# A change to a kernel

A Trainium2 kernel in raw Bass. Each change is traced through the code before it is run; then its result is given, and at the end why.

## The inputs

From the reference program:

~~~python
D_MODEL = 2048
BATCH = 1
SEQ = 256
DEPTH = 1
CHUNK = 64
EPS = 1e-6
MIX_WIDTH = D_MODEL
SSD_HEAD_DIM = 64
SSD_INNER = MIX_WIDTH // 2
SSD_HEADS = SSD_INNER // SSD_HEAD_DIM
SSD_GROUPS = 2
SSD_STATE = 128
SSD_CONV = 4
SSD_CONV_DIM = SSD_INNER + 2 * SSD_GROUPS * SSD_STATE
FOX_HEAD_DIM = 64
FOX_INNER = MIX_WIDTH - SSD_INNER
FOX_HEADS = FOX_INNER // FOX_HEAD_DIM
Q_BLOCK = 128
PEER_HEADS = 8
PEER_N_KEYS = 128
PEER_N_EXPERTS = PEER_N_KEYS * PEER_N_KEYS
PEER_KEY_DIM = 256
PEER_TOPK = 16
PEER_TOKEN_BLOCK = 128
IN_SPLITS = (SSD_INNER, SSD_CONV_DIM, SSD_HEADS, FOX_INNER, FOX_INNER, FOX_INNER, FOX_HEADS)
IN_PROJ_DIM = sum(IN_SPLITS)
N_MEM = 256
HEAD_DIM = 128
N_ATTN_HEADS = 8
ATTN_WIDTH = N_ATTN_HEADS * HEAD_DIM
CONV_CH = D_MODEL // 2
MIX_WIDTH_2 = ATTN_WIDTH + CONV_CH
IN_WIDTH = 3 * ATTN_WIDTH + 2 * CONV_CH
CONV_K = 31
MOBA_BLOCK = 256
MOBA_TOPK = 3
Q_CHUNK = 64
N_BUCKETS = 32
MAX_DISTANCE = 2048
N_CROSS_HEADS = 4
CROSS_HEAD_DIM = 128
def setup_inputs(seed=0):
    out = dict(first_inputs(seed))
    for name, value in second_inputs(seed + 1).items():
        if name != "x":
            out[name + "_2"] = value
    return out
def setup_inputs(seed=0):
    import zlib
    import numpy as np
    out = dict(_drawn_inputs(seed))
    spreads = {}
    factors = {'g_mix_2': 5.426,
     'conv_b_2': 3.152,
     'conv_ln_g_2': 5.822,
     'conv_ln_b_2': 6.466,
     'g_cross_2': 8.0,
     'g_mem_2': 8.0,
     'g_mlp_2': 9.465,
     'g_final_2': 7.911}
    for name, (base, spread) in spreads.items():
        noise = np.random.default_rng([zlib.crc32(name.encode()), seed]).standard_normal(out[name].shape)
        drawn = base * np.exp(spread * noise) if base else spread * noise
        out[name] = __import__('jax').numpy.asarray(drawn.astype(out[name].dtype))
    for name, factor in factors.items():
        out[name] = (out[name] * factor).astype(out[name].dtype)
    return out
~~~

## The kernel

This version passes the check below. Parts that the changes do not touch are left out, as marked.

~~~python
import numpy as np
import concourse.bass as bass
from concourse import mybir
from concourse.alu_op_type import AluOpType as ALU
from contextlib import ExitStack
F32 = mybir.dt.float32
F32R = mybir.dt.float32r
U32 = mybir.dt.uint32
ACT = mybir.ActivationFunctionType
AX = mybir.AxisListType
P = 128
D = 2048
T = 256
TT = T // P
KT = D // P
# ... lines 16 to 19 left out
NEG = -3.0e38
SSD_INNER, SSD_HEADS, SSD_CONV, XBC_TILES, Z_TILES = 1024, 16, 4, 12, 8
# ... lines 22 to 29 stand in the diff
BUCKETS, REL = 32, 2 * T - 1
FF_ROUNDS = 4
PEER_ROUNDS = 8
STREAM = [("xbc", "F", 12), ("v1", "R", 8), ("z", "F", 8), ("qk1", "F", 16), ("out1", "R", 16), ("wq", "F", 16)]
STREAM += [("u0", "F", 16), ("u1", "F", 16), ("e0", "F", 16), ("e1", "F", 16)]
for _r in range(2, PEER_ROUNDS):
# ... lines 36 to 38 left out
for _r in range(FF_ROUNDS):
# ... lines 40 to 44 left out
for _name, _kind, _n in STREAM:
# ... lines 46 to 64 left out
class Steps:
    def __init__(self, eng, sem):
        self.eng, self.sem, self.n, self.loops = eng, sem, 0, []
# ... lines 68 to 72 left out
    def do(self, inst):
        self.did(inst)
        self.wait()
    def enter(self, var, per):
        self.loops.append((var, per, self.n))
    def leave(self, times):
        _, per, first = self.loops.pop()
# ... lines 80 to 89 left out
def build(nc, x_in, mem_in, stream, cols_in, consts_in, rows_in, wide_in, wdtf_in, keys_in,
          rel_in, onehot_in, u_rows, v_rows, out):
    ctx = ExitStack()
    with ctx:
        base = [-(-nc.sbuf_base // 32) * 32]
        def at(name, shape, dt, offset):
            return nc.alloc_sbuf_tensor_at(name, shape, dt, offset=offset)
        def sb(name, shape, dt=F32):
            size = int(np.prod(shape[1:])) * 4
            t = at(name, shape, dt, base[0])
            base[0] += -(-size // 32) * 32
            return t
        def psum(name):
            return ctx.enter_context(nc.psum_tensor(name, [P, 512], F32))
        def sem(name):
            return ctx.enter_context(nc.semaphore(name))
# ... lines 106 to 113 left out
        a2 = [a2_both[:, :, h, :] for h in range(2)]
        x_at = base[0]
        x = sb("x", [P, TT, D])
        work_at = base[0]
        WORK = 47104
# ... lines 119 to 125 left out
        tmp = sb("tmp", [P, 4, T])
        sp = sb("sp", [P, 6, TT, 32])
        acum = sb("acum", [P, 4, SSD_HEADS])
        stat = sb("stat", [P, 16])
        pick_idx = sb("pick_idx", [G, PICKS], U32)
        pick_f = sb("pick_f", [G, PICKS])
# ... lines 132 to 138 stand in the diff
        root4 = sb("root4", [P, 4])
        eps_ms = sb("eps_ms", [P, TT])
        amax = sb("amax", [P, 4, TT])
        asum = sb("asum", [P, 4, TT])
        assert base[0] <= nc.sbuf_usable_end, (base[0], nc.sbuf_usable_end)
        def C(name, a=0, b=None):
            lo, hi = CONSTS[name]
            return consts[:, lo + a:(hi if b is None else lo + b)]
# ... lines 147 to 172 left out
        pk = work_at + 32768
# ... lines 174 to 180 left out
        picked = at("picked", [P, TT, 3, PICKS], F32, pk + 6656)
# ... lines 182 to 199 left out
        conv = at("conv", [P, CONV_TILES, T], F32, work_at)
        k2 = at("k2", [P, ATTN_HEADS, T], F32, work_at + 8192)
        v2 = at("v2", [P, TT, 1024], F32, work_at + 8192)
# ... lines 203 to 211 stand in the diff
        ckT = at("ckT", [P, 4, T], F32, work_at + 40960)
        cv = at("cv", [P, TT, 512], F32, work_at + 34816)
        junk_part = at("junk_part", [P, 512], F32, work_at + 45056)
        cqT = at("cqT", [P, 4, T], F32, work_at + 24576)
        norm = at("norm", [P, TT, D], F32, work_at)
        bank = [psum(f"bank{i}") for i in range(8)]
# ... lines 218 to 240 left out
        normed = sem("normed")
        tr_done = sem("tr_done")
        tmp_full = sem("tmp_full")
        tmp_split = sem("tmp_split")
# ... lines 245 to 279 left out
        s_wide = sem("s_wide")
# ... lines 281 to 291 left out
        g_write = [sem(f"g_write{i}") for i in range(2)]
        g_early = sem("g_early")
        g_full = [sem(f"g_full{i}") for i in range(4)]
        s_xd = sem("s_xd")
# ... lines 296 to 302 stand in the diff
        s_xm = sem("s_xm")
        sel_done = sem("sel_done")
        sel_added = sem("sel_added")
# ... lines 306 to 313 left out
        g_used = sem("g_used")
# ... lines 315 to 330 left out
        seg_raw = sem("seg_raw")
        s_mem = sem("s_mem")
# ... lines 333 to 338 stand in the diff
        NQ = {n: i for i, n in enumerate(NORMS)}
        SQ = {n: i for i, n in enumerate(n for n in NORMS if n not in ("ln2", "final"))}
        OUT1_FREE, DOWN_FREE = 4 * ROUND0["out1"] + 4, 4 * ROUND0[f"down{FF_ROUNDS - 1}"] + 4
        BUILDS = ["ln1", "ln2"] + [f"u{r}" for r in range(2, PEER_ROUNDS)] + ["gmem", "gmix", "gcross", "gmlp"]
        BUILDS += [f"up{r}" for r in range(FF_ROUNDS)]
        BQ = {n: 16 * i for i, n in enumerate(BUILDS)}
        TRQ = {n: 16 * i for i, n in enumerate(n for n in BUILDS if n[0] != "u")}
# ... lines 346 to 355 left out
        def e0_tile(half, k):
            return e0_both[:, half, k * T:k * T + TD]
        def e1_tile(half, k):
            at0 = k * T if half else E1_HI + k * TD
            return e1_both[:, at0:at0 + TD]
        def e1_pair(k):
            hi = e1_tile(0, k)
# ... lines 363 to 377 stand in the diff
                      pv=[(0, 0, 2 * P, 0), (1, 2 * P, P, P)], width=3 * P)
        FULL = dict(segs=[(0, 2 * P), (2 * P, 2 * P)], turns=[(0, 0), (2 * P, P), (P, 2 * P), (3 * P, 3 * P)],
                    pv=[(0, 0, 2 * P, 0), (1, 2 * P, 2 * P, 0)], width=4 * P)
        FOX = dict(CAUSAL, name="fox", heads=FOX_HEADS, d=64, masked=True, p=fox_p, slots=4, t=fox_t, t_slots=2,
                   s_banks=[4], o_banks=[7, 5], heads_out=2, dst=a2, kt=Z_TILES)
# ... lines 383 to 406 left out
        def _(sp_eng):
# ... lines 408 to 425 left out
        def _(pool):
# ... lines 427 to 445 left out
            for tt in range(TT):
                eng.wait_ge(sq_done, tt + 1)
                own.do(eng.tensor_scalar(stat[:, 4 + tt:5 + tt], stat[:, tt:tt + 1], 1.0 / D, EPS, ALU.mult, ALU.add))
                eng.tensor_tensor(stat[:, 2 + tt:3 + tt], stat[:, 4 + tt:5 + tt], stat[:, 12 + tt:13 + tt], ALU.pow).then_inc(rs_first, 1)
# ... lines 450 to 464 left out
            eng.tensor_tensor(stat[:, 2:4], stat[:, 4:6], stat[:, 12:14], ALU.pow).then_inc(rs_done, 1)
            eng.wait_ge(mm_done, UNIT0["wq"])
            eng.dma_start(keys[:, :, :], keys_in).then_inc(s_keys, 16)
# ... lines 468 to 479 stand in the diff
            def gather(n):
                src = u_rows if n < GJ else v_rows
                eng.indirect_dma_start(got[:, n % 2, :], None, src,
# ... lines 483 to 504 stand in the diff
                        if kind == "u" and k % 4 == 3 and r < PEER_ROUNDS - 1:
                            eng.wait_ge(g_used, 16 * r + k + 1)
                            load_gates(r + 1, k // 4)
                        n = JOB_AT.get((kind, r, k))
                        if n is not None and n + 2 < 2 * GJ:
                            eng.wait_ge(got_used, n + 1)
                            gather(n + 2)
# ... lines 512 to 520 stand in the diff
            eng.wait_ge(mm_done, UNIT0["vg"] + 1)
            eng.dma_start(rel_sb[:, :], rel_in).then_inc(s_rel, 16)
            eng.dma_start(oneh_sb[:, :], onehot_in).then_inc(s_rel, 16)
# ... lines 524 to 531 left out
            eng.dma_start(wide[:, :], wide_in[1:2, :].partition_broadcast(P)).then_inc(s_wide, 16)
            eng.wait_ge(fmean_done, 1)
            eng.tensor_tensor(stat[:, 2:4], stat[:, 4:6], stat[:, 12:14], ALU.pow).then_inc(rs_done, 1)
        @block.scalar
        def _(act):
            eng = nc.scalar
            def hi(landed, k):
                eng.wait_ge(raw_full[k % RAW], landed)
                eng.activation(w_hi[k % SPLIT][:, :], raw[:, k % RAW, :], ACT.Copy).then_inc(hi_done, 1)
# ... lines 541 to 549 left out
            def ahead_rest(u):
                k = u + 2
                eng.wait_ge(mm_done, u + 1)
                eng.activation(w_hi[k % SPLIT][:, PART:UNIT], raw[:, k % RAW, PART:UNIT], ACT.Copy).then_inc(hi_done, 1)
# ... lines 554 to 569 left out
            def row_units(name, pairs, evict=None, last=False, r=None, skip=0):
# ... lines 571 to 577 left out
                if last:
                    for j in range(6):
# ... lines 580 to 586 stand in the diff
                for tt in range(TT):
                    square(name, src, tt)
            def scaled_tile(name, kt):
                eng.wait_ge(tr_done, TRQ[name] + kt + 1)
                eng.activation(BUILT[name][0][:, kt, :], bank[4 + kt % RING[name]][:, 0:T], ACT.Copy, scale=col(name, kt))\
                    .then_inc(tmp_full, 1)
# ... lines 593 to 598 left out
            def head_exp(a, i):
                h = HEAD0[a["name"]] + i
                eng.wait_ge(at_max, h + 1)
                for q, (c, n) in enumerate(a["segs"]):
                    dst = a["p"][:, i % a["slots"], c:c + n]
                    src = dst if a["masked"] else bank[a["s_banks"][i % 2]][:, c:c + n]
                    eng.activation(dst, src, ACT.Exp, bias=amax[:, i % 4, q:q + 1],
                                   scale=1.0 if a["masked"] else stat[:, 2 + q:3 + q],
                                   accum_out=asum[:, i % 4, q:q + 1]).then_inc(at_exp, 1)
            def head_copy(a, i):
# ... lines 609 to 612 left out
                eng.activation(a["t"][:, i % a["t_slots"], 0:a["width"]], bank[6][:, 0:a["width"]], ACT.Copy).then_inc(at_tc, 1)
            junk_early = at("junk_early", [P, D], F32, work_at + 36864)
            junk_late = at("junk_late", [P, D], F32, a2_at)
# ... lines 616 to 639 left out
            def mix_unit(s):
# ... lines 641 to 649 left out
                elif s < 32:
# ... lines 651 to 655 left out
                    for half in range(2):
                        rows64 = slice(64 * half, 64 * half + 64)
                        inst = eng.activation(qk_pad[rows64, t % 4, c + half, :], bank[s % 4][rows64, 0:T], ACT.Copy,
                                              scale=64 ** -0.5 if c == 0 else 1.0)
# ... lines 660 to 701 left out
            def norm_chunk(c):
                cs = slice(c * 512, c * 512 + 512)
                eng.activation(norm[:, 1, cs], x[:, 1, cs], ACT.Copy, scale=stat[:, 3:4]).then_inc(norm_act, 1)
            eng.wait_ge(rs_done, NQ["ln2"] + 1)
# ... lines 706 to 712 left out
            for s in range(WQ_STEPS):
                if s in KEYS_AT:
                    h = KEYS_AT[s]
                    eng.wait_ge(sk_done, h + 1)
                    for tt in range(TT):
                        eng.activation(s_sb[tt][:, 2 * h:2 * h + 2, :], bank[4 + h % 4][:, tt * T:tt * T + T]
                                       .rearrange("p (a n) -> p a n", a=2), ACT.Copy).then_inc(sk_copied, 1)
                if s < 16:
                    eng.wait_ge(mm_done, UNIT0["wq"] + s + 1)
                    eng.activation(qT[:, s, :], bank[s % 4][:, 0:T], ACT.Copy).then_inc(bank_free, 1)
# ... lines 723 to 728 stand in the diff
                eng.activation(sc[:, tt, :, :], sc[:, tt, :, :], ACT.Exp).then_inc(sm_act, 1)
            def evict_group(q):
                block, half = q // 4, (q // 4) % 2
                if q % 4 == 0 and block >= 2:
                    eng.wait_ge(g_write[half], 16 * (block // 2))
                eng.wait_ge(g_mm, 4 * q + 4)
                eng.activation(stage[:, half, :, 4 * (q % 4):4 * (q % 4) + 4].rearrange("p n t -> p t n"),
                               bank[4 + q % 4][:, :].rearrange("p (t n) -> p t n", t=4), ACT.Copy).then_inc(g_evict, 1)
                if q % 4 == 3:
                    eng.wait_ge(g_evict, q + 1)
                    eng.dma_start(gates_d[block, :, :], stage[:, half, :, :].rearrange("p n t -> p (n t)"))\
                        .then_inc(g_write[half], 16)
# ... lines 741 to 743 left out
            for k in range(16):
# ... lines 745 to 748 left out
                eng.activation(act1[:, k, 0:TD], bank[k % 4][:, 0:TD], ACT.Gelu).then_inc(bank_free, 1)
                ahead(u)
                for q in groups[4:]:
                    evict_group(q)
            for name in ("e0", "e1"):
# ... lines 754 to 759 stand in the diff
                    ahead_first(u)
                    eng.wait_ge(mm_done, u + 1)
                    eng.wait_ge(tmp_split, n - 3)
                    eng.activation(tmp[:, j, 0:TD], bank[j][:, TD:2 * TD], ACT.Copy).then_inc(pair_copied, 1)
                    if k < 15:
# ... lines 765 to 779 stand in the diff
                    ahead_first(UNIT0[f"e{r}"] + k)
# ... lines 781 to 787 stand in the diff
                    eng.activation(junk_part[:, :], src[:, tt, c * 512:c * 512 + 512], ACT.Square,
# ... lines 789 to 804 stand in the diff
            for j in range(8):
                if 3 <= j < 7:
                    for kt in range(4 * (j - 3), 4 * (j - 3) + 4):
                        scaled_tile("gmix", kt)
                eng.wait_ge(mm_done, UNIT0["ck"] + j + 1)
                if j < 4:
                    eng.activation(ckT[:, j, :], bank[j][:, 0:T], ACT.Copy).then_inc(bank_free, 1)
                ahead(UNIT0["ck"] + j)
            for tt in range(TT):
                eng.activation(cv[:, tt, :], bank[tt][:, :], ACT.Copy).then_inc(bank_free, 1 + 2 * tt)
            def mix2_unit(s):
# ... lines 816 to 818 left out
                if s < 16 and s % 2 == 0:
                    eng.activation(val[:, i, :], bank[s % 4][:, 0:T], ACT.Copy).then_inc(bank_free, 1)
# ... lines 821 to 824 left out
                elif s < 32 and s % 2 == 0:
                    eng.activation(q2[:, i, :], bank[s % 4][:, 0:T], ACT.Copy, scale=128 ** -0.5).then_inc(bank_free, 1)
                elif s < 32:
                    eng.activation(k2[:, i, :], bank[s % 4][:, 0:T], ACT.Copy).then_inc(bank_free, 1)
# ... lines 829 to 906 left out
        def _(dve):
# ... lines 908 to 920 left out
            def scaled_lo(name, kt):
                dst = BUILT[name]
                eng.wait_ge(tmp_full, BQ[name] + kt + 1)
                eng.scalar_tensor_tensor(dst[1][:, kt, :], bank[4 + kt % RING[name]][:, 0:T], col(name, kt),
                                         dst[0][:, kt, :].bitcast(F32), ALU.mult, ALU.subtract).then_inc(tmp_split, 1)
# ... lines 926 to 972 left out
            def normalise(name, src, dst, wide_n=None):
                eng.wait_ge(rs_done, NQ[name] + 1)
                if wide_n:
                    eng.wait_ge(s_wide, 16 * wide_n)
                for tt in range(TT):
                    if wide_n:
                        i = eng.scalar_tensor_tensor(dst[:, tt, :], src[:, tt, :], stat[:, 2 + tt:3 + tt], wide[:, :],
                                                     ALU.mult, ALU.mult)
                    else:
                        i = eng.tensor_scalar(dst[:, tt, :], src[:, tt, :], stat[:, 2 + tt:3 + tt], None, ALU.mult)
                    i.then_inc(fin if name == "final" else (resid if name == "lnf" else normed), 1)
# ... lines 984 to 1057 left out
            def convolve(n):
# ... lines 1059 to 1065 left out
                for d in (1, 2, 3):
                    inst = eng.scalar_tensor_tensor(t[:, d:T], inT[:, i, 0:T - d], w[3 - d], t[:, d:T], ALU.mult, ALU.add)
# ... lines 1068 to 1200 left out
            for s in range(2 * PEER_HEADS + 6):
# ... lines 1202 to 1209 left out
                    best8(k, (key_rows(one) if one is not None else []) + (pair_rows(two) if two is not None else []))
                if s < 16:
# ... lines 1212 to 1217 stand in the diff
                own.did(eng.tensor_copy(first[:, :], sc[:, tt, :, 0]))
                pf = pos[tt][:, :, :].rearrange("p h k -> p (h k)")
# ... lines 1220 to 1222 left out
                eng.tensor_tensor(sc[:, tt, :, :], sc[:, tt, :, :],
                                  first[:, :].unsqueeze(2).to_broadcast([P, PEER_HEADS, TOPK]),
                                  ALU.subtract).then_inc(sm_dve, 1)
# ... lines 1226 to 1271 left out
            def blocks(ap):
                return ap.rearrange("p (b t) -> p b t", t=TBLOCK)
            def weigh(tile, g, j):
                eng.tensor_tensor(blocks(tile), blocks(tile), gates_of(g, j), ALU.mult).then_inc(g_used, 1)
            def gated0(g):
                if g >= 2:
                    eng.wait_ge(g_full[g], 16)
# ... lines 1279 to 1285 stand in the diff
                own.wait()
                for n in range(4 * g, 4 * g + 4):
                    eng.tensor_tensor(e0_tile(1, n), act0[:, n, 0:TD], e0_tile(0, n).bitcast(F32), ALU.subtract)\
# ... lines 1289 to 1295 stand in the diff
                eng.wait_ge(g_used, 16 + k + 1)
                own.do(eng.tensor_copy(e1_tile(0, k), act1[:, k, 0:TD]))
                eng.tensor_tensor(e1_tile(1, k), act1[:, k, 0:TD], e1_tile(0, k).bitcast(F32), ALU.subtract)\
                    .then_inc(e1_ready, 1)
            def accumulate(r, k):
# ... lines 1301 to 1306 left out
                else:
                    own.do(eng.tensor_tensor(acc, bank[k % 4][:, 0:TD], acc, ALU.add))
                eng.tensor_tensor(acc, bank[k % 4][:, TD:2 * TD], acc, ALU.add).then_inc(bank_free, 1)
            def pair_add(r, k):
                n, j = 16 * (r - 2) + k + 1, k % 4
                eng.wait_ge(pair_copied, n)
# ... lines 1313 to 1346 stand in the diff
                    xs = xm[:, tt, c * 512:c * 512 + 512]
                    eng.tensor_tensor(xs, bank[6 + tt][:, :], xs, ALU.add).then_inc(acc_merged, 1)
            def widen(c):
                if c == 0:
                    eng.wait_ge(s_wide, 16)
                for tt in range(TT):
                    eng.wait_ge(xsq_done, 2 * c + tt + 1)
                    xs = xm[:, tt, c * 512:c * 512 + 512]
                    eng.tensor_tensor(xs, xs, wide_l[:, c * 512:c * 512 + 512], ALU.mult).then_inc(y_ready, 1)
            def means():
# ... lines 1357 to 1360 left out
                eng.scalar_tensor_tensor(mean4[:, 2:4], mean4[:, 0:2], EPS, mean4[:, 2:4], ALU.mult, ALU.add).then_inc(mean_done, 1)
            u1 = UNIT0["u1"]
            eng.wait_ge(g_early, TBLOCKS)
# ... lines 1364 to 1377 left out
            for r in range(2, PEER_ROUNDS):
                for k in range(16):
# ... lines 1380 to 1410 stand in the diff
                    merge((j - 6) // 4)
                if j in (7, 11, 15):
# ... lines 1413 to 1416 left out
            for j in range(8):
# ... lines 1418 to 1421 left out
                if j == 0:
                    eng.wait_ge(root_done, 1)
                    for tt in range(TT):
                        eng.tensor_scalar(norm[:, tt, :], xm[:, tt, :], root4[:, 2 + tt:3 + tt], None, ALU.mult).then_inc(normed, 1)
# ... lines 1426 to 1429 left out
            def tap(i, d):
                w = COLS["cw2"][0] + (CONV_K - 1 - d) * CONV_TILES + i
                w = cols[:, w:w + 1]
                if d == 0:
                    inst = eng.tensor_scalar(conv[:, i, :], val[:, i, :], w, col("cb2", i), ALU.mult, ALU.add)
                else:
                    eng.wait_ge(dve_own, tap_done[i])
                    inst = eng.scalar_tensor_tensor(conv[:, i, d:T], val[:, i, 0:T - d], w, conv[:, i, d:T], ALU.mult, ALU.add)
# ... lines 1438 to 1506 left out
            def square(r, n0):
                def extra(g, j):
                    eng.wait_ge(tmp_full, lin(n0 + j + 1, (r, RT), (g, 4)))
                    own.do(eng.tensor_tensor(tmp[:, j, :], tmp[:, j, :], bank[j][:, 0:T], ALU.add))
                    eng.sem_inc(bank_free, 1)
                    own.do(eng.scalar_tensor_tensor(tmp[:, j, :], tmp[:, j, :], 0.0, tmp[:, j, :], ALU.max, ALU.mult))
                    split(a2, None, tmp[:, j, :], tmp_split, ap=bass.ds(lin(j, (g, 4)), 1))
                return extra
# ... lines 1515 to 1543 left out
        def _(pe):
            eng = nc.tensor
            mm = nc.tensor.matmul
            def feature_unit(j, act_t, built=None, between=None, c0=0, c1=T, tile=None, ready=None):
# ... lines 1548 to 1550 left out
                for kt in range(KT):
# ... lines 1552 to 1558 left out
                    last = mm(o, lo[:, ks], tile(0, kt), start=False, stop=kt == KT - 1)
# ... lines 1560 to 1563 left out
            def paired_unit(j, both, built=None, between=None, c0=0, c1=T, tile=None, ready=None, part=False):
# ... lines 1565 to 1568 left out
                for kt in range(KT):
# ... lines 1570 to 1574 left out
                    pair, last = tile(kt), kt == KT - 1
                    if not last:
                        mm(o, hi[:, ks], pair, start=kt == 0, stop=False)
                    inst = mm(o2, lo[:, ks], pair[:, 0, :], start=False, stop=False, skip_group_check=True)
# ... lines 1579 to 1619 left out
            def turn_tile(name, src, kt):
                ring = RING[name]
                if kt >= ring:
                    eng.wait_ge(tmp_split, BQ[name] + kt - ring + 1)
                for tt in range(TT):
                    last = eng.transpose(bank[4 + kt % ring][:, tt * P:tt * P + P], src[:, tt, kt * P:kt * P + P], C("ident"))
                last.then_inc(tr_done, 1)
# ... lines 1627 to 1662 left out
            for kt in range(KT):
                for n, (w, h) in enumerate([(0, 0), (0, 1), (1, 0)]):
                    last = mm(bank[6][0:32, 0:T], wd[w][:, kt, :], a1[h][:, kt, :], start=kt == 0 and n == 0,
# ... lines 1666 to 1668 left out
            for tt in range(TT):
                last = eng.transpose(bank[7][:, 32 * tt:32 * tt + 32], dtf[:, tt * P:tt * P + P], C("ident")[0:32, 0:32])
# ... lines 1671 to 1685 left out
            def values_turn(n):
# ... lines 1687 to 1692 left out
                for i in range(4):
                    last = eng.transpose(bank[6 + n % 2][:, i * P:i * P + P], inT[:, half * 4 + i, tt * P:tt * P + P], C("ident"))
                last.then_inc(xs_done, 1)
            def arow(n):
# ... lines 1697 to 1700 left out
                for h in range(2):
                    for tt in range(TT):
                        last = mm(bank[4 + n % 2][:, h * T + tt * P:h * T + tt * P + P],
# ... lines 1704 to 1788 left out
                    turn_tile("ln2", norm, kt)
# ... lines 1790 to 1794 left out
            for s in range(WQ_STEPS):
                if s in KEYS_AT:
# ... lines 1797 to 1802 left out
                    for tt in range(TT):
                        for n in (2 * h, 2 * h + 1):
                            c = tt * T + (n % 2) * P
                            last = mm(bank[4 + h % 4][:, c:c + P], qT[:, n, tt * P:tt * P + P], keys[:, n, :],
# ... lines 1807 to 1813 left out
            def picks_turn():
                eng.wait_ge(picks_done, TT)
                for n in range(3):
                    for tt in range(TT):
                        o = bank[6 + n // 2][:, (n % 2) * T + tt * P:(n % 2) * T + tt * P + P]
                        last = eng.transpose(o, picked[:, tt, n, :], C("ident"))
                last.then_inc(pickT_psum, 1)
# ... lines 1821 to 1839 left out
            feature("e0", 16, None, unit=part_unit, tile=e0_pair, c1=TD, ready=lambda kt: eng.wait_ge(a2_ready, Z_TILES + kt + 1))
            feature("e1", 16, None, unit=part_unit, tile=e1_pair, c1=TD, ready=lambda kt: eng.wait_ge(e1_ready, kt + 1))
            def gated_tile(name, r):
                def ready(kt):
                    eng.wait_ge(tmp_split, lin(BQ[name] + kt + 1, (r, RT)))
                return ready
# ... lines 1846 to 1861 stand in the diff
            def acc_turn(c):
                if c > 0:
                    eng.wait_ge(acc_merged, 2 * c)
                eng.wait_ge(bank_free, 4 * ROUND0["e7"] + 4 + 4 * (c + 1))
                for tt in range(TT):
                    for i in range(4):
# ... lines 1868 to 1879 stand in the diff
                eng.wait_ge(bank_free, 4 * ROUND0["e7"] + j + 1)
                part_unit(j, a2_both, c1=TD, ready=gated_tile("u7", None) if j == 0 else None)
# ... lines 1882 to 1884 left out
            for j in range(8):
                if j == 3:
                    eng.wait_ge(normed, 6)
# ... lines 1888 to 2011 left out
    return np.stack([_feature_units(a), _feature_units(b)], axis=1).reshape(-1, P, UNIT)
# ... lines 2013 to 2017 left out
def _bucket(dist):
# ... lines 2019 to 2022 left out
    return np.where(dist < exact, dist, np.minimum(large, BUCKETS - 1))
def _constants():
    p, c = np.arange(P)[:, None], np.arange(P)[None, :]
    tri = (p <= c).astype(np.float32)
    causal = np.where(p >= c, 0.0, NEG).astype(np.float32)
    consts = np.concatenate([
# ... lines 2029 to 2035 stand in the diff
    return np.ascontiguousarray(consts), onehot
def kernel(**inputs):
    import concourse.bacc as bacc
    from concourse.bass_utils import run_bass_kernel_spmd as run
    a = {k: np.asarray(v) for k, v in inputs.items()}
# ... lines 2041 to 2082 left out
~~~

## The check

Each version is built for the chip and then run in the instruction-level simulator with its race detector on. The run must end, and the outputs must be finite and agree with the reference within bounds. A version can fail by a data race, a semaphore race, a deadlock, NaN or inf, wrong values, a read of memory that it has not written, or a refusal by the build. The simulator fills memory that was never written with NaN and refuses most reads of bytes that still belong to an earlier tile.

## Change 1, to the kernel above

~~~diff
--- before.py
+++ after.py
@@ -22,8 +22,9 @@
 FOX_HEADS = 16
 PEER_HEADS, PEER_KEYS, TOPK = 8, 128, 16
 PICKS = PEER_HEADS * TOPK
-G = 32
-GROUPS_G, GJ = P // G, PICKS // (P // G)
+SETS = [(0, 32), (32, 16)]
+G = GJ = sum(n for _, n in SETS)
+SET_DMAS = sum(P // n for _, n in SETS)
 TD = T - G
 TBLOCK, TBLOCKS = 16, TD // 16
 ATTN_HEADS, CONV_TILES, CONV_K, CROSS_HEADS = 8, 8, 31, 4
@@ -132,7 +133,7 @@
         row_idx = sb("row_idx", [P, GJ], U32)
         row_gate = sb("row_gate", [P, GJ])
         row_dot = sb("row_dot", [P, GJ])
-        row_rs = sb("row_rs", [P, 1])
+        row_rs = sb("row_rs", [P, len(SETS)])
         psq = sb("psq", [P, 2, TT, 4])
         half_pow = sb("half_pow", [P, 4])
         mean4 = sb("mean4", [P, 4])
@@ -203,9 +204,11 @@
         ln_buf = at("ln_buf", [P, 2, T], F32, wdtf_at)
         accT = at("accT", [P, KT, T], F32, x_at)
         got = at("got", [P, 2, D], F32, work_at)
+        xw = at("xw", [P, D], F32, work_at)
         wide2 = at("wide2", [P, D], F32, work_at + 8192)
-        h_rows = at("h_rows", [P, D], F32, pk)
-        acc_rows = at("acc_rows", [P, D], F32, pk)
+        rows_at = work_at + 16384 + 4 * TBLOCKS * 4 * TBLOCK * 4
+        set_rows = [at(f"set_rows{i}", [P, D], F32, rows_at + 8192 * i) for i in range(len(SETS))]
+        assert rows_at + 8192 * len(SETS) <= work_at + WORK
         xm = at("xm", [P, TT, D], F32, work_at + 16384)
         mem = at("mem", [P, TT, D], F32, work_at)
         wide_l = at("wide_l", [P, D], F32, pk)
@@ -296,7 +299,10 @@
         idx_done = sem("idx_done")
         s_idx = sem("s_idx")
         s_rows = sem("s_rows")
-        rows_done = sem("rows_done")
+        s_wide2 = sem("s_wide2")
+        xw_done = sem("xw_done")
+        s_xw = sem("s_xw")
+        act_hi = sem("act_hi")
         s_got = [sem(f"s_got{i}") for i in range(2)]
         got_used = sem("got_used")
         row_act = sem("row_act")
@@ -333,6 +339,7 @@
         s_out = sem("s_out")
         fin = sem("fin")
         gates_d = nc.dram_tensor("gates_scratch", (TBLOCKS, P, PEER_KEYS * TBLOCK), F32, kind="Internal").ap()
+        xw_d = nc.dram_tensor("xw_scratch", (G, D), F32, kind="Internal").ap()
         x_d = nc.dram_tensor("x_scratch", (T, D), F32, kind="Internal").ap()
         rel_d = nc.dram_tensor("rel_scratch", (ATTN_HEADS, 512), F32, kind="Internal").ap()
         NORMS = ["ln1", "ln2", "gmem", "gcross", "gmlp", "final"]
@@ -363,15 +370,21 @@
             return bass.AP(tensor=hi.tensor, offset=hi.offset,
                            ap=[[E1_SPAN, P], [k * T - E1_HI - k * TD, 2], [1, TD]])
         PART = 3 * UNIT // 4
-        JOBS_U, JOBS_E = (1, 4, 7, 10, 13), tuple(range(0, 16, 2))
+        JOBS = {"u": (1, 3, 5, 6, 8, 10, 11, 13), "e": (0, 2, 3, 5, 6, 8, 10, 11, 13, 14)}
+        JOBS_FIRST = (3, 5, 6, 8, 9, 11, 12, 13)
+        JOBS_LAST = (1, 3, 5, 7, 9, 11)
         JOB_AT, _n = {}, 0
-        for _r in range(2, PEER_ROUNDS - 1):
-            for _kind, _ks in (("u", JOBS_U), ("e", JOBS_E)):
-                for _k in _ks:
+        for _r in range(2, PEER_ROUNDS):
+            for _kind in "ue":
+                for _k in JOBS_LAST if _r == PEER_ROUNDS - 1 else JOBS_FIRST if (_kind, _r) == ("u", 2) else JOBS[_kind]:
                     if _n < 2 * GJ:
                         JOB_AT[_kind, _r, _k] = _n
                         _n += 1
         assert _n == 2 * GJ
+        def set_of(j):
+            return next(i for i, (t0, n) in enumerate(SETS) if t0 <= j < t0 + n)
+        GMEM_AT = {5 + j: (2 * j, 2 * j + 1) for j in range(5)}
+        GMEM_AT.update({10 + j: (10 + j,) for j in range(6)})
         ROW_ACT_AT = next(at for at, n in JOB_AT.items() if n == GJ)
         HEAD0 = {"fox": 0, "moba": FOX_HEADS, "cross": FOX_HEADS + ATTN_HEADS}
         CAUSAL = dict(segs=[(0, P), (P, 2 * P)], turns=[(0, 0), (P, P), (2 * P, 2 * P)],
@@ -468,12 +481,18 @@
             eng.wait_ge(resid, 2)
             eng.dma_start(x_d.rearrange("(t p) d -> p t d", p=P), x[:, :, :]).then_inc(s_xd, 16)
             eng.wait_ge(s_xd, 16)
+            eng.wait_ge(tr_done, TRQ["ln2"] + 16)
+            eng.dma_start(wide2[0:G, :], wide_in[2:3, :].partition_broadcast(G)).then_inc(s_wide2, 16)
+            eng.wait_ge(xw_done, 1)
+            eng.dma_start(xw_d, xw[0:G, :]).then_inc(s_xw, 16)
             eng.wait_ge(idx_done, 1)
-            for c in range(GROUPS_G):
-                ps, js = slice(c * G, c * G + G), slice(c * GJ, c * GJ + GJ)
-                eng.dma_start(row_idx[ps, :], pick_idx[:, js]).then_inc(s_idx, 16)
-                eng.dma_start(row_gate[ps, :], picked[0:G, 0, 2, js]).then_inc(s_idx, 16)
-                eng.dma_start(row_rs[ps, :], stat[0:G, 2:3]).then_inc(s_idx, 16)
+            for i, (t0, n) in enumerate(SETS):
+                ts = slice(t0, t0 + n)
+                for c in range(P // n):
+                    ps, js = slice(c * n, c * n + n), slice(c * n, c * n + n)
+                    eng.dma_start(row_idx[ps, ts], pick_idx[ts, js]).then_inc(s_idx, 16)
+                    eng.dma_start(row_gate[ps, ts], picked[ts, 0, 2, js]).then_inc(s_idx, 16)
+                    eng.dma_start(row_rs[ps, i:i + 1], stat[ts, 2:3]).then_inc(s_idx, 16)
             def load_gates(r, g):
                 src = gates_d[:, :, (16 * r + 4 * g) * TBLOCK:(16 * r + 4 * g + 4) * TBLOCK]
                 eng.dma_start(gbuf[:, g, :, :], src.rearrange("b p n -> p b n")).then_inc(g_full[g], 16)
@@ -483,22 +502,21 @@
                                        bass.IndirectOffsetOnAxis(ap=row_idx[:, n % GJ:n % GJ + 1], axis=0))\
                     .then_inc(s_got[n % 2], 16)
             for i in range(2):
-                eng.wait_ge(g_write[i], 16 * (TBLOCKS // 2))
+                eng.wait_ge(g_write[i], 16 * ((TBLOCKS + 1 - i) // 2))
             load_gates(0, 2)
             load_gates(0, 3)
             for r in range(1, 3):
                 for g in range(4):
                     eng.wait_ge(g_used, 16 * (r - 1) + 4 * (g + 1))
                     load_gates(r, g)
-            eng.wait_ge(s_idx, 16 * 3 * GROUPS_G)
+            eng.wait_ge(s_idx, 16 * 3 * SET_DMAS)
             eng.wait_ge(mm_done, UNIT0["e1"])
             gather(0)
-            eng.dma_start(wide2[:, :], wide_in[2:3, :].partition_broadcast(P)).then_inc(s_rows, 16)
+            gather(1)
             eng.wait_ge(mm_done, UNIT0["u2"])
-            for c in range(GROUPS_G):
-                eng.dma_start(h_rows[c * G:c * G + G, :], x_d[0:G, :]).then_inc(s_rows, 16)
-            eng.wait_ge(rows_done, 1)
-            gather(1)
+            for i, (t0, n) in enumerate(SETS):
+                src = bass.AP(tensor=xw_d.tensor, offset=t0 * D, ap=[[0, P // n], [D, n], [1, D]])
+                eng.dma_start(set_rows[i][:, :], src).then_inc(s_rows, 16)
             for r in range(2, PEER_ROUNDS):
                 for kind in "ue":
                     for k in range(16):
@@ -512,9 +530,10 @@
             eng.wait_ge(got_used, 2 * GJ)
             eng.dma_start(mem[:, :, :], mem_in.rearrange("(t p) d -> p t d", p=P)).then_inc(s_mem, 16)
             rsqrt("gmem")
-            eng.dma_start(wide_l[:, :], wide_in[0:1, :].partition_broadcast(P)).then_inc(s_wide, 16)
             eng.wait_ge(g_used, 16 * PEER_ROUNDS)
             eng.dma_start(xm[:, :, :], x_d.rearrange("(t p) d -> p t d", p=P)).then_inc(s_xm, 16)
+            eng.wait_ge(sel_done, 2)
+            eng.dma_start(wide_l[:, :], wide_in[0:1, :].partition_broadcast(P)).then_inc(s_wide, 16)
             eng.wait_ge(pow_set, 1)
             eng.wait_ge(mean_done, 1)
             eng.tensor_tensor(root4[:, :], mean4[:, :], half_pow[:, :], ALU.pow).then_inc(root_done, 1)
@@ -580,7 +599,7 @@
                         ahead(u0 + 8 * loops + j)
             def square(name, src, tt):
                 junk = junk_early if name in ("ln1", "ln2") else junk_cross if name == "gcross" else \
-                    acc_rows if name == "gmem" else junk_late
+                    set_rows[0] if name == "gmem" else junk_late
                 eng.activation(junk[:, :], src[:, tt, :], ACT.Square, accum_out=stat[:, tt:tt + 1]).then_inc(sq_done, 1)
                 eng.wait_ge(sq_done, TT * SQ[name] + tt + 1)
             def squares(name, src):
@@ -723,6 +742,7 @@
                     ahead(UNIT0["wq"] + s)
             def gelu0(g, j):
                 eng.activation(act0[:, g * 4 + j, 0:TD], bank[j][:, 0:TD], ACT.Gelu).then_inc(bank_free, 1)
+            eng.wait_ge(s_xw, 16)
             feature("u0", 16, 0, gelu0, unroll=True)
             for tt in range(TT):
                 eng.wait_ge(sm_dve, tt + 1)
@@ -754,6 +774,13 @@
                 for k in range(16):
                     ahead_first(UNIT0[name] + k)
                     ahead_rest(UNIT0[name] + k)
+            def row_gelu():
+                for i, (t0, n) in enumerate(SETS):
+                    ts = slice(t0, t0 + n)
+                    eng.activation(row_dot[:, ts], row_dot[:, ts], ACT.Gelu, scale=row_rs[:, i:i + 1]).then_inc(row_act, 1)
+            def cast(r, k):
+                eng.wait_ge(g_used, 16 * r + k + 1)
+                eng.activation(a2[0][:, k, 0:TD], tmp[:, k % 4, 0:TD], ACT.Copy).then_inc(act_hi, 1)
             for r in range(2, PEER_ROUNDS):
                 for k in range(16):
                     u, n, j = UNIT0[f"u{r}"] + k, BQ[f"u{r}"] + k, k % 4
@@ -765,15 +792,14 @@
                         ahead_rest(u)
                     eng.wait_ge(pair_sum, 16 * (r - 2) + k + 1)
                     eng.activation(tmp[:, j, 0:TD], tmp[:, j, 0:TD], ACT.Gelu).then_inc(tmp_full, 1)
+                    if k >= 1:
+                        cast(r, k - 1)
                     if k == 15:
                         ahead_rest(u)
+                        cast(r, 15)
                     if ("u", r, k) == ROW_ACT_AT:
                         eng.wait_ge(got_used, GJ)
-                        eng.activation(row_dot[:, :], row_dot[:, :], ACT.Gelu, scale=row_rs[:, :]).then_inc(row_act, 1)
-                    if r == PEER_ROUNDS - 1 and k in (6, 8):
-                        eng.wait_ge(sel_done, 1)
-                        eng.wait_ge(s_mem, 16)
-                        square("gmem", mem, (k - 6) // 2)
+                        row_gelu()
                 if r == PEER_ROUNDS - 1:
                     break
                 for k in range(16):
@@ -781,7 +807,7 @@
                     ahead_rest(UNIT0[f"e{r}"] + k)
                     if ("e", r, k) == ROW_ACT_AT:
                         eng.wait_ge(got_used, GJ)
-                        eng.activation(row_dot[:, :], row_dot[:, :], ACT.Gelu, scale=row_rs[:, :]).then_inc(row_act, 1)
+                        row_gelu()
             def part_square(which, src, c):
                 for tt in range(TT):
                     eng.wait_ge(y_ready if which else acc_merged, 2 * c + tt + 1)
@@ -789,16 +815,18 @@
                                    accum_out=psq[:, which, tt, c:c + 1]).then_inc(ysq2_done if which else xsq_done, 1)
                     eng.wait_ge(ysq2_done if which else xsq_done, 2 * c + tt + 1)
             for j in range(16):
-                if j == 0:
-                    scaled_tile("gmem", 0)
-                if j < 15:
-                    scaled_tile("gmem", j + 1)
+                for kt in GMEM_AT.get(j, ()):
+                    scaled_tile("gmem", kt)
                 if j in (7, 11, 15):
                     part_square(0, xm, (j - 7) // 4)
                 if j in (8, 12):
                     part_square(1, xm, (j - 8) // 4)
                 ahead_first(UNIT0["e7"] + j)
                 ahead_rest(UNIT0["e7"] + j)
+                if j < TT:
+                    eng.wait_ge(sel_done, 1)
+                    eng.wait_ge(s_mem, 16)
+                    square("gmem", mem, j)
             part_square(1, xm, 2)
             part_square(0, xm, 3)
             part_square(1, xm, 3)
@@ -1212,6 +1240,9 @@
                     ahead(UNIT0["wq"] + s)
                 else:
                     fill()
+                if s == 2:
+                    eng.wait_ge(s_wide2, 16)
+                    eng.tensor_tensor(xw[0:G, :], x[0:G, 0, :], wide2[0:G, :], ALU.mult).then_inc(xw_done, 1)
             for tt in range(TT):
                 own.did(eng.tensor_copy(top_f[:, :, :], top_i[tt][:, :, :]))
                 tf = top_f[:, :, :].rearrange("p (h two) k -> p h two k", two=2)
@@ -1279,7 +1310,7 @@
                 for j in range(4):
                     weigh(act0[:, 4 * g + j, 0:TD], g, j)
                 if g % 2 == 0:
-                    eng.wait_ge(g_write[g // 2], 16 * (TBLOCKS // 2))
+                    eng.wait_ge(g_write[g // 2], 16 * ((TBLOCKS + 1 - g // 2) // 2))
                 for n in range(4 * g, 4 * g + 4):
                     eng.wait_ge(g_used, n + 1)
                     own.did(eng.tensor_copy(e0_tile(0, n), act0[:, n, 0:TD]))
@@ -1289,7 +1320,7 @@
                         .then_inc(a2_ready, 1)
             def gated1(k):
                 if k == 0:
-                    eng.wait_ge(s_idx, 16 * 3 * GROUPS_G)
+                    eng.wait_ge(s_idx, 16 * 3 * SET_DMAS)
                 if k % 4 == 0:
                     eng.wait_ge(g_full[k // 4], 16 * (1 + (k >= 8)))
                 weigh(act1[:, k, 0:TD], k // 4, k % 4)
@@ -1313,34 +1344,39 @@
                 eng.tensor_tensor(tmp[:, j, 0:TD], tmp[:, j, 0:TD], bank[j][:, 0:TD], ALU.add).then_inc(pair_sum, 1)
                 eng.wait_ge(pair_sum, n)
                 eng.sem_inc(bank_free, 1)
-            def gating(r, k):
+            def gate_hidden(r, k):
                 g, j = k // 4, k % 4
-                t = tmp[:, j, 0:TD]
                 if j == 0:
                     eng.wait_ge(g_full[g], 16 * (r + (g >= 2)))
                 eng.wait_ge(tmp_full, BQ[f"u{r}"] + k + 1)
-                weigh(t, g, j)
-                eng.wait_ge(g_used, 16 * r + k + 1)
-                own.do(eng.tensor_copy(a2[0][:, k, 0:TD], t))
-                eng.tensor_tensor(a2[1][:, k, 0:TD], t, a2[0][:, k, 0:TD].bitcast(F32), ALU.subtract).then_inc(tmp_split, 1)
+                weigh(tmp[:, j, 0:TD], g, j)
+            def act_lo(r, k):
+                eng.wait_ge(act_hi, 16 * (r - 2) + k + 1)
+                eng.tensor_tensor(a2[1][:, k, 0:TD], tmp[:, k % 4, 0:TD], a2[0][:, k, 0:TD].bitcast(F32), ALU.subtract)\
+                    .then_inc(tmp_split, 1)
             def job(n):
                 rows_got = got[:, n % 2, :]
                 if n == GJ:
-                    eng.wait_ge(row_act, 1)
+                    eng.wait_ge(row_act, len(SETS))
                     own.do(eng.tensor_tensor(row_gate[:, :], row_gate[:, :], row_dot[:, :], ALU.mult))
+                if n == 0:
+                    eng.wait_ge(s_rows, 16 * len(SETS))
                 eng.wait_ge(s_got[n % 2], 16 * (n // 2 + 1))
+                m = n % GJ
+                rows_set, g = set_rows[set_of(m)], row_gate[:, m:m + 1]
                 if n < GJ:
-                    inst = eng.tensor_tensor_reduce(rows_got, rows_got, h_rows[:, :], 1.0, 0.0, ALU.mult, ALU.add, row_dot[:, n:n + 1])
-                elif n == GJ:
-                    inst = eng.tensor_scalar(acc_rows[:, :], rows_got, row_gate[:, 0:1], None, ALU.mult)
+                    inst = eng.tensor_tensor_reduce(rows_got, rows_got, rows_set[:, :], 1.0, 0.0, ALU.mult, ALU.add, row_dot[:, n:n + 1])
+                elif m in [t0 for t0, _ in SETS]:
+                    inst = eng.tensor_scalar(rows_set[:, :], rows_got, g, None, ALU.mult)
                 else:
                     eng.wait_ge(got_used, n)
-                    inst = eng.scalar_tensor_tensor(acc_rows[:, :], rows_got, row_gate[:, n - GJ:n - GJ + 1], acc_rows[:, :],
-                                                    ALU.mult, ALU.add)
+                    inst = eng.scalar_tensor_tensor(rows_set[:, :], rows_got, g, rows_set[:, :], ALU.mult, ALU.add)
                 inst.then_inc(got_used, 1)
-            def sel_add():
-                eng.wait_ge(sel_done, 1)
-                eng.tensor_copy(accT[:, :, 0:G], bank[4][:, :].rearrange("p (k g) -> p k g", g=G)).then_inc(sel_added, 1)
+            def sel_add(i):
+                t0, n = SETS[i]
+                b = bank[(4, 6)[i]][:, 0:KT * n]
+                eng.wait_ge(sel_done, i + 1)
+                eng.tensor_copy(accT[:, :, t0:t0 + n], b.rearrange("p (k g) -> p k g", g=n)).then_inc(sel_added, 1)
             def merge(c):
                 for tt in range(TT):
                     eng.wait_ge(acc_turned, 2 * c + tt + 1)
@@ -1380,31 +1416,29 @@
                     pair_add(r, k)
                     if k < 15:
                         ahead(UNIT0[f"u{r}"] + k)
-                    gating(r, k)
+                    gate_hidden(r, k)
+                    if k > 0:
+                        act_lo(r, k - 1)
                     if k == 15:
+                        act_lo(r, 15)
                         ahead(UNIT0[f"u{r}"] + k)
-                    if (r, k) == (2, 1):
-                        eng.wait_ge(s_rows, 16 * (1 + GROUPS_G))
-                        eng.tensor_tensor(h_rows[:, :], h_rows[:, :], wide2[:, :], ALU.mult).then_inc(rows_done, 1)
-                        eng.wait_ge(rows_done, 1)
                     if ("u", r, k) in JOB_AT:
                         job(JOB_AT["u", r, k])
-                    if (r, k) == (PEER_ROUNDS - 1, 5):
-                        sel_add()
-                    if (r, k) == (PEER_ROUNDS - 1, 11):
-                        normalise("gmem", mem, mem)
+                    if (r, k) == (PEER_ROUNDS - 1, 6):
+                        sel_add(0)
                 for k in range(16 if r < PEER_ROUNDS - 1 else 0):
                     accumulate(r, k)
                     ahead(UNIT0[f"e{r}"] + k)
                     if ("e", r, k) in JOB_AT:
                         job(JOB_AT["e", r, k])
             for j in range(16):
-                if j == 0:
-                    scaled_lo("gmem", 0)
-                if j < 15:
-                    scaled_lo("gmem", j + 1)
+                for kt in GMEM_AT.get(j, ()):
+                    scaled_lo("gmem", kt)
                 accumulate(7, j)
                 ahead(UNIT0["e7"] + j)
+                if j == 2:
+                    sel_add(1)
+                    normalise("gmem", mem, mem)
                 if j in (6, 10, 14):
                     if j == 6:
                         eng.wait_ge(s_xm, 16)
@@ -1846,16 +1880,18 @@
             with eng.Fori(0, PEER_ROUNDS - 3) as r:
                 feature("u2", 16, a1_both, r, unit=part_unit, rb=EB, c0=G)
                 feature("e2", 16, a2_both, r, unit=part_unit, rb=EB, c1=TD, ready=gated_tile("u2", r))
-            def sel_rows(h):
+            def sel_rows(i, h):
+                t0, n = SETS[i]
                 if h == 0:
-                    eng.wait_ge(got_used, 2 * GJ)
+                    eng.wait_ge(got_used, GJ + t0 + n)
                 for kt in range(8 * h, 8 * h + 8):
-                    last = mm(bank[4][:, kt * G:kt * G + G], acc_rows[:, kt * P:kt * P + P], C("sel"), start=True, stop=True)
+                    last = mm(bank[(4, 6)[i]][:, kt * n:kt * n + n], set_rows[i][:, kt * P:kt * P + P], C("sel", t0, t0 + n),
+                              start=True, stop=True)
                 if h == 1:
                     last.then_inc(sel_done, 1)
             for k in range(16):
-                if k in (2, 3):
-                    sel_rows(k - 2)
+                if k in (3, 4):
+                    sel_rows(0, k - 3)
                 eng.wait_ge(split_done, UNIT0["u7"] + k + 1)
                 eng.wait_ge(bank_free, 4 * ROUND0["u7"] + k + 1)
                 part_unit(k, a1_both, c0=G)
@@ -1868,12 +1904,13 @@
                         last = eng.transpose(bank[6 + tt][:, i * P:i * P + P], accT[:, 4 * c + i, tt * P:tt * P + P], C("ident"))
                     last.then_inc(acc_turned, 1)
             for j in range(16):
-                if j == 0:
-                    eng.wait_ge(sel_added, 1)
+                if j in (0, 1):
+                    sel_rows(1, j)
+                if j == 5:
+                    eng.wait_ge(sel_added, 2)
                     eng.wait_ge(normed, 4)
-                    turn_tile("gmem", mem, 0)
-                if j < 15:
-                    turn_tile("gmem", mem, j + 1)
+                for kt in GMEM_AT.get(j, ()):
+                    turn_tile("gmem", mem, kt)
                 if j in (5, 9, 13):
                     acc_turn((j - 5) // 4)
                 eng.wait_ge(split_done, UNIT0["e7"] + j + 1)
@@ -2029,7 +2066,7 @@
         np.eye(P, dtype=np.float32), tri, np.ones((P, P), np.float32), -tri, 1 - tri,
         (p + c == P - 1).astype(np.float32), np.zeros((P, P), np.float32), causal,
         np.broadcast_to(np.arange(P, dtype=np.float32), (P, P)),
-        (p % G == np.arange(G)[None, :]).astype(np.float32)], axis=1)
+        *[(p % n == np.arange(n)[None, :]).astype(np.float32) for _, n in SETS]], axis=1)
     onehot = np.zeros((BUCKETS, REL), np.float32)
     j = np.arange(REL)
     onehot[_bucket(np.maximum(T - 1 - j, 0)), j] = 1.0
~~~

### Trace

1. Hunks in order.
- Constants: SETS gives G=GJ=48, SET_DMAS=4+8=12, TD=208, TBLOCKS=13.
- `row_rs` becomes [P,2]. `xw` aliases `work_at`; `set_rows` replaces `h_rows`/`acc_rows`.
- New semaphores `s_wide2`, `xw_done`, `s_xw`, `act_hi`; new DRAM `xw_d`.
- New job tables and GMEM_AT.
- Pool: x·wide2 goes to DRAM early, index DMAs run per set, `gather(1)` is earlier, `set_rows` loads, `wide_l` loads later.
- ACT: `cast`, `row_gelu`, gmem squares moved into e7.
- DVE: `xw`, `gate_hidden`/`act_lo`, `job`, two `sel_add`.
- PE: two `sel_rows` in banks 4 and 6; gmem turns start at j=5. The `sel` constant is split.

2. Space. `rows_at` = work_at+16384+4·13·4·16·4 = work_at+29696. The sets take 29696..37888 and 37888..46080, and 46080 ≤ 47104, so the assert holds. The growth in `base` is small: three row arrays gain 64 bytes each. The `sel` block gains 16 columns; the line defining CONSTS widths is left out.

3. Job count. r=2 has 8+10 (n=0..17); r=3 18..35; r=4 u 36..43, e 44..53; r=5 54..71; r=6 u 72..79, e 80..89; r=7 u 90..95. The total is 96, so `assert _n == 2 * GJ` holds. n=48 is at ("e",4,8), after job 47 at k=6. ACT waits `got_used` 48, makes two gelus, and DVE waits `row_act` 2. No cycle.

4. Does a gather stall the pool against DVE? Gathers 0 and 1 precede the loop; `gather(n+2)` waits `got_used` n+1. Job n uses `s_got[n%2]` at 16·(n//2+1). For n=95 that is 768, reached by gather 95, issued at job 93's place (u,7,7). `load_gates` waits g_used 16r+k+1, incremented by `weigh` before the job of the same k. Every gather a job needs was issued at an earlier place, so this moves.

5. Who writes `xw` and `wide2`? Both alias `norm`. Pool waits `tr_done` TRQ["ln2"]+16, so all reads of `norm` are finished, then loads wide2[0:48]. DVE at s==2 waits `s_wide2` and writes `xw`; pool waits `xw_done` before storing. Does DVE's wait close a cycle? Besides the pool's earlier waits, `resid` and `s_xd` among them, pool's load needs only PE's ln2 transposes, the last of which come in wq's first unit. The placement of `qT` and `s_sb` is in left-out lines; no printed line puts them on these bytes.

6. Is `xw_d` written before it is read? Pool never waits `s_xw` itself. ACT has `eng.wait_ge(s_xw, 16)` before u0's gelus, those raise `bank_free`, PE needs that to go on, and pool reads after `mm_done` UNIT0["u2"]. The chain orders the store before the load, and likewise before `gather(0)` overwrites `xw`. `gather(1)` overwrites `wide2`, whose only reader ended at `xw_done`.

7. The load of `set_rows`: source [[0,P//n],[D,n],[1,D]] is 4·32·2048 = 262144 elements, equal to the destination's 128·2048; set 1 is 8·16·2048. Shapes differ in rank (3 against 2); dim 0 on the SBUF side is still the partition. The printed lines do not say whether the builder insists on equal shapes. Row p gets token t0+p%n, which matches the index DMAs (partition c·n+i) and `sel` (p % n). Earlier tenants of the bytes, `picked` among them, were read by DMAs counted in `s_idx`, 16·36, and by PE work before u2.

8. Set reuse. Jobs 0..47 read; job 48 overwrites set 0 after `row_act`, which follows `got_used` 48. Job 80 (m=32) overwrites set 1. Job 81 waits `got_used` 81, so its accumulator is complete. Job 0 waits `s_rows` 32, the full total of two DMAs.

9. `cast` and `act_lo`. At ACT trip k, gelu(k) precedes `cast(k-1)`, which needs g_used 16r+k from DVE's `gate_hidden(k-1)`, whose tmp_full was given a trip before. DVE then does gate_hidden(k), act_lo(k-1). At k=15 ACT does cast(14), ahead_rest, cast(15); DVE does act_lo(14), act_lo(15), then `ahead`. ACT's ahead_rest needs only mm_done of that unit, already met. The final act_hi count is 96 = 16·5+16.

10. Can the slot or a2 be overwritten too early? ACT's write to tmp[k%4] at k+4 waits `tmp_split` n-3, reached by act_lo(k), which itself waited on cast(k). a2[0] was read by the previous e round; g_used 16r+1 comes from DVE after its `accumulate` calls, which read the finished banks. PE's `gated_tile` waits tmp_split, behind both halves. This closes.

11. Odd TBLOCKS. Blocks 0,2,…,12 are seven on half 0, six on half 1; (13+1-0)//2=7 and (13+1-1)//2=6 match in pool and `gated0`. The distribution of the 52 groups over u1 is in left-out lines.

12. Selection. `sel_rows(0)` at u7 k=3 waits got_used 80, reached in r=6. It fills 16·32=512 columns of bank 4. `sel_add(0)` at DVE k=6 waits sel_done 1. `sel_rows(1)` at e7 j=0,1 waits 96, met at u7 k=11; it fills 256 columns of bank 6. DVE j=2 reads it after sel_done 2. The next writer of bank 6 is `acc_turn(0)` at j=5, behind `sel_added` 2. The Trainium skill makes any same-bank overlap of two engines an error; here each is separated.

13. gmem. ACT squares at e7 j=0,1 wait sel_done 1 (junk is set_rows[0]) and s_mem. Pool's rsqrt follows, DVE normalises at j=2, and PE waits normed 4 at j=5. PE units 2 to 4 need DVE's work only up to `ahead(UNIT0["e7"] + 2)`, which stands before the normalise, so PE reaches j=5 without that. GMEM_AT runs tiles 0..9 over j=5..9, then 10..15. PE at j=6 needs tmp_split of tiles 0,1, which ACT and DVE give at the start of j=5. DVE j=6's merge and ACT j=7's part_square follow that order too.

14. `xm` covers 16384..32768 and meets set_rows[0]; pool loads it after rsqrt("gmem"), which follows the squares and so sel_done 1, and after g_used 128. `wide_l` at 32768..40960 meets both sets and waits sel_done 2. `junk_part` at 45056 meets set 1; ACT at j=7 has already waited for later PE transposes.

15. Every suspicion closed on printed lines. The riskiest new access is the read of `xw_d`, closed indirectly by ACT's `s_xw` wait. What remains is the rank-3 source of the `set_rows` DMA and aliases in left-out lines. The forecast is that it passes.

Verdict before the run: it passes the check (chance of passing: 73 in 100).

### Result

The version passed the check. It also gave the right result on a Trainium2 chip.

## Why change 1 passed

A near version deadlocked:

~~~text
DeadlockException: Deadlock detected!
simulate(): machine quiescent with 42 timeline(s) still parked — deadlock:
  core 0 I-16262: parked on SemWait { wait: SyncWait { sync_type: semaphore, id: 127, ant_name: Some("normed"), wait_mode: sem_ge_imm, wait_value: Some(6), wait_reg: None }, receive_overhead_ns: 29 }
  core 0 I-20897: parked on SemWait { wait: SyncWait { sync_type: semaphore, id: 105, ant_name: Some("split_done"), wait_mode: sem_ge_reg, wait_value: None, wait_reg: Some("SP_tmp_164") }, receive_overhead_ns: 0 }
[cut]
~~~

From that version to this one:

~~~diff
--- before.py
+++ after.py
@@ -1909,5 +1909,5 @@
                 if j == 5:
                     eng.wait_ge(sel_added, 2)
-                    eng.wait_ge(normed, 6)
+                    eng.wait_ge(normed, 4)
                 for kt in GMEM_AT.get(j, ()):
                     turn_tile("gmem", mem, kt)
~~~

The riskiest spot is PE's new guard `if j == 5:`, which now precedes the gmem turns. Its `eng.wait_ge(normed, 4)` must be met by work that needs nothing from PE's unit 5 or later.

DVE raises `normed` by 2 in `normalise("gmem", mem, mem)` at `j == 2`. That step needs ACT's squares at j = 0 and 1, the pool's `rsqrt("gmem")` and `sel_done` 2, all of which are earlier.

The next two increments come from `eng.tensor_scalar(norm[:, tt, :], xm[:, tt, :], root4[...])` in the following loop. They wait for `root_done`, which needs `mean_done`, which needs the merges of `acc_turn`. PE issues `acc_turn(0)` only after the `j == 5` wait. A later PE wait, `eng.wait_ge(normed, 6)` at j = 3 of that loop, agrees that 4 is the gmem value. The earlier increments stand in left-out lines.

The near version asked for 6 at j = 5, so PE waited for work behind itself. Its message shows an instruction parked on `normed` with `wait_value: Some(6)`, likely this one. The parked `split_done` wait is likely a consequence. The rule comes from the code: a wait's value must be reachable by increments that do not depend on later instructions of the waiting engine.

The trace in hindsight. The forecast was right. Step 13 decided it: it places gmem's normalise at j=2 before PE's wait at j=5, and shows units 2 to 4 do not need it. It repeats "PE waits normed 4" without counting who raises `normed` to 4 or 6, the very point the near version breaks.

Step 3 is false: "n=48 is at ("e",4,8), after job 47 at k=6". Jobs 44 to 48 fall on k = 0, 2, 3, 5, 6, so n=48 is at ("e",4,6), after job 47 at k=5. Step 12 states the skill's rule too broadly: two engines collide on the same bank and the same 32-partition quadrant, not on any part of a bank; the accesses here span all 128 partitions, so its conclusion stands.

The result settles step 7's doubt on the DMA's rank and, for the simulator and the chip run, the aliases left open in step 5 and the group order in step 11, which rested on left-out lines.

To carry over. When a change moves a semaphore wait to another loop trip, count the increments up to its value and check that none depends on instructions the waiting engine issues after that wait.
